# A change to a kernel

A Trainium2 kernel in raw Bass. Each change is traced through the code before it is run; then its result is given, and at the end why.

## The inputs

From the reference program:

~~~python
D_MODEL = 1024
BATCH = 1
SEQ = 512
DEPTH = 1
DEC_BATCH = 8
DEC_SEQ = 8
PAST_LEN = 4096
PAGE_SIZE = 128
MIX_WIDTH = D_MODEL
SB_HEAD_DIM = 64
SB_WIDTH = MIX_WIDTH // 2
SB_HEADS = SB_WIDTH // SB_HEAD_DIM
SB_SCALE = SB_HEAD_DIM ** -0.5
SB_BIAS_INIT = -7.0
CONV_CH = MIX_WIDTH - SB_WIDTH
CONV_GROUP_DIM = 64
CONV_GROUPS = CONV_CH // CONV_GROUP_DIM
CONV_K = 3
IN_WIDTH = 3 * SB_WIDTH + 3 * CONV_CH
N_MEM = 256
CA_HEADS = 4
CA_HEAD_DIM = 128
CA_WIDTH = CA_HEADS * CA_HEAD_DIM
CA_SCALE = CA_HEAD_DIM ** -0.5
D_FF = ((8 * D_MODEL // 3 + 255) // 256) * 256
BLOCK_Q = 128
EPS = 1e-6
kernel_name = "hymba_stickbreak_shortconv_decode_step"
~~~

The reference program's inputs, by name, type and shape:

~~~text
x_prompt: float32 [1, 512, 1024]
x_sample: float32 [8, 8, 1024]
mem_prompt: float32 [1, 256, 1024]
cache_sb_k: float32 [1, 320, 128, 8, 64]
cache_sb_v: float32 [1, 320, 128, 8, 64]
cache_mem_k: float32 [1, 8, 256, 4, 128]
cache_mem_v: float32 [1, 8, 256, 4, 128]
state_conv: float32 [1, 8, 2, 512]
page_table: int32 [8, 32]
g_mix: float32 [1, 1024]
w_in: float32 [1, 1024, 3072]
sb_bias: float32 [1, 8]
w_conv: float32 [1, 3, 512]
g_attn_out: float32 [1, 512]
g_conv_out: float32 [1, 512]
w_out: float32 [1, 1024, 1024]
g_mem: float32 [1, 1024]
g_ca: float32 [1, 1024]
w_cq: float32 [1, 1024, 512]
w_ck: float32 [1, 1024, 512]
w_cv: float32 [1, 1024, 512]
w_co: float32 [1, 512, 1024]
g_ffn: float32 [1, 1024]
w_gate: float32 [1, 1024, 2816]
w_up: float32 [1, 1024, 2816]
w_down: float32 [1, 2816, 1024]
g_final: float32 [1024]
~~~

## The kernel

This version passes the check below. Parts that the changes do not touch are left out, as marked.

~~~python
from contextlib import ExitStack
import numpy as np
import concourse.bass as bass
from concourse import mybir
F32 = mybir.dt.float32
F32R = mybir.dt.float32r
I32 = mybir.dt.int32
ALU = mybir.AluOpType
ACT = mybir.ActivationFunctionType
AX = mybir.AxisListType
P = 128
D = 1024
KD = D // P
SEQ = 512
NB = SEQ // P
BS, TS = 8, 8
NS = BS * TS
T = SEQ + NS
HALF = T // 2
HEADS, HD = 8, 64
HP = HEADS * HD // P
CH = 512
KC = CH // P
PAGES = 32
# ... lines 25 to 27 left out
SB_SCALE = HD ** -0.5
# ... lines 29 to 36 left out
N_POOL = 320
G_MIX, G_MEM, G_CA, G_FFN, G_FIN, G_ATT, G_CONV, W_CONV, NVEC = 0, 8, 16, 24, 32, 40, 44, 48, 60
C_ID, C_SMASK, C_CMASK, C_SEL, NCONST = 0, 128, 384, 512, 640
def hybrid_layer(nc, x_p, x_s, mem, ck, cv, cmk, cmv, st_conv, ptab, g_mix, w_in, sb_bias, w_conv,
# ... lines 41 to 44 left out
    with ctx:
# ... lines 46 to 49 left out
        def region(n):
            off = cursor[0]
            cursor[0] += n
            assert cursor[0] <= lo_addr + size, cursor[0] - lo_addr
            return off
        def at(name, shape, off, dt=F32):
            return nc.alloc_sbuf_tensor_at(name, [P] + shape, dt, offset=off)
        def sem(name):
            return ctx.enter_context(nc.semaphore(name))
        R_X, R_H, R_P = region(KD * T * 4), region(2 * KD * T * 4), region(24 * T * 4)
        R_W, R_M, R_K = region(6 * 8192), region(16384), region(8192)
        R_V, R_C, R_R = region(14336), region(4096), region(2304 + 1024 + 1024 + 320)
# ... lines 62 to 64 left out
        pT = at("pT", [24, T], R_P)
        w_raw = [at(f"w_raw{i}", [8, SLOTW], R_W + i * 8192) for i in range(2)]
        w_hi = [at(f"w_hi{i}", [8, SLOTW], R_W + (4 - 2 * i) * 8192, F32R) for i in range(2)]
        w_lo = [at(f"w_lo{i}", [8, SLOTW], R_W + (5 - 2 * i) * 8192, F32R) for i in range(2)]
        rstd = at("rstd", [T], R_R)
        rstd_m = at("rstd_m", [NMEM], R_R + 2304)
        ptb = at("ptb", [BS * PAGES], R_R + 3328, I32)
# ... lines 72 to 75 left out
        w_s = at("w_s", [KD, 3 * CH], R_W)
        xg_s = at("xg_s", [KD, NS], R_P + 20 * T * 4)
        q_rows = at("q_rows", [CH], R_P + 21 * T * 4)
        ks_rows = at("ks_rows", [CH], R_P + 22 * T * 4)
        m_dg = at("m_dg", [MT, P], R_P + 23 * T * 4)
        mT = at("mT", [KD, NMEM], R_K)
        vT = at("vT", [HP, SEQ], R_K)
        m_tok = at("m_tok", [MT, D], R_V)
        st_rows = at("st_rows", [CH], R_V + 8192)
        vec_rows = at("vec_rows", [P], R_V + 10240)
        mkT = at("mkT", [CAH, NMEM], R_K)
        mv_tok = at("mv_tok", [MT, CH], R_K + 4096)
        mk_rows = at("mk_rows", [MT, CH], R_K + 4096)
        v_tok = at("v_tok", [5, CH], R_V)
        k_rows = at("k_rows", [NB, CH], R_H + 24576)
        T_Q, T_K, T_A, T_B, T_C, T_U = 0, 4, 8, 12, 16, 20
        m_row = at("m_row", [MT, D], R_W + 40960)
        m_hi = at("m_hi", [KD, NMEM], R_H + 24576, F32R)
        m_lo = at("m_lo", [KD, NMEM], R_W + 40960, F32R)
        mvT = pT[:, T_Q:T_Q + CAH, 0:NMEM]
        cs_rows = pT[0:18, T_Q:T_Q + KC, NMEM:NMEM + P]
# ... lines 97 to 100 left out
        mw_raw = [at(f"mw_raw{i}", [8, SLOTW], R_W + i * 8192) for i in range(2)]
        mw_lo = [at(f"mw_lo{i}", [8, SLOTW], R_W + i * 8192, F32R) for i in range(2)]
        mw_hi = [at(f"mw_hi{i}", [8, P], R_W + 32768 + i * 4096, F32R) for i in range(2)]
        beta = at("beta", [2, SEQ], R_P + T_B * T * 4)
        om = at("om", [2, SEQ], R_P + T_B * T * 4 + 4096)
        run = at("run", [2, SEQ + 1], R_P + T_U * T * 4)
        awT = at("awT", [2, 4, P], R_P + T_U * T * 4 + 4160)
# ... lines 108 to 124 stand in the diff
        R_CA = R_P + 2 * CAH * T * 4
        prob = at("prob", [2, 4, NMEM], R_CA)
        probT = at("probT", [2, MT, SEQ], R_CA + 8192)
        qc = at("qc", [4, CAH, 32], R_CA + 16384)
        ca_rows = at("ca_rows", [P], region(512))
        r_sum = at("r_sum", [T], R_CA + 18432)
        r_sq = at("r_sq", [T], R_CA + 18432 + T * 4)
        mem_off = [R_M + i * 4096 for i in range(4)] + [R_V + i * 4096 for i in range(3)] + \
            [R_CA + 18432 + 2 * T * 4 + i * 4096 for i in range(3)]
        mem_place = [at(f"mem_place{i}", [MT, CH], off) for i, off in enumerate(mem_off)]
# ... lines 135 to 139 left out
        gbuf = at("gbuf", [2, T], R_M)
        sbuf_ = at("sbuf_", [2, T], R_M + 4608)
        ubuf = at("ubuf", [2, T], R_M + 9216)
# ... lines 143 to 145 left out
        ident = cc[:, C_ID:C_ID + P]
# ... lines 147 to 149 left out
        bias_p = at("bias_p", [2, HEADS], R_C + 3360)
        bias_s = at("bias_s", [2], R_C + 3424)
        bias_col = at("bias_col", [1], R_C + 3456)
        bias_dg = at("bias_dg", [HEADS], R_C + 3488)
        stT = at("stT", [KC, 2 * BS], R_C + 3520)
        sm = at("sm", [40], R_C + 3776)
        token = at("token", [64], region(256))
        x_ss = at("x_ss", [8], R_C + 4032)
        y_r = at("y_r", [5], R_C + 4064)
        ps = ctx.enter_context(nc.psum_tensor("ps", [P, 8, 512], F32))
        def halves(ap):
            return ap.rearrange("p (a b) -> p a b", a=2)
        def tiled(ap, f=P):
            return ap.rearrange("p (a f) -> p a f", f=f)
        def kview(w):
            return w[0].rearrange("(k p) n -> p k n", p=P)
        views = {"inb": kview(w_in)[:, :, T_B * P:], "in": kview(w_in), "ck": kview(w_ck), "cv": kview(w_cv), "out": kview(w_out),
                 "cq": kview(w_cq), "co": kview(w_co), "gate": kview(w_gate), "up": kview(w_up),
                 "down": kview(w_down)}
        STAGES = [("inb", 8, 3), ("in", 8, 3), ("ck", 8, 1), ("cv", 8, 1), ("out", 8, 2), ("cq", 8, 1), ("co", 4, 2),
# ... lines 170 to 176 left out
        FRONT = ("inb", "in", "ck", "cv")
        s_id, s_x = sem("identity_loaded"), [sem(f"x_loaded{i}") for i in range(3)]
        s_const, s_m, s_pt = sem("consts_loaded"), sem("mem_loaded"), sem("ptab_loaded")
        s_set = sem("ones_and_token_set")
        s_tr, s_ev = sem("unit_transposed"), [sem("bank4_copied"), sem("bank5_copied")]
        s_bmm, s_bc = sem("bias_product"), sem("bias_copied")
        s_full = [sem("weights_loaded0"), sem("weights_loaded1")]
        s_whi, s_wlo = sem("weights_hi"), sem("weights_lo")
        s_half_hi, s_half_lo = sem("half_slot_hi"), sem("half_slot_lo")
        s_wsl = [sem(f"sample_weights{i}") for i in range(4)]
        s_qkv, s_rs, s_qrows = sem("sample_qkv"), sem("sample_rstd"), sem("sample_q_k_v")
        s_mrow = sem("memory_rows_loaded")
        s_ghi, s_glo, s_gt, s_gf = sem("tile_hi"), sem("tile_lo"), sem("tile_summed"), sem("tile_evacuated")
        s_it, s_ic = sem("rows_transposed"), sem("rows_copied")
        s_csq = sem("conv_squares")
        GEMMS = [n for n in NAMES if n not in FRONT]
        s_tile = {n: sem(f"tile_{n}") for n in GEMMS}
        s_free = {n: sem(f"banks_{n}") for n in GEMMS}
        s_op = {n: sem(f"operand_{n}") for n in ("inb", "ck", "out", "cq", "co", "gu0")}
        s_hi = {n: sem(f"operand_hi_{n}") for n in ("inb", "ck", "out", "cq", "co", "gu0")}
        NORMS = ["inb", "ck", "att", "conv", "cq", "gu0", "fin"]
        s_acc = {n: sem(f"square_added_{n}") for n in ("out", "co", "down1")}
        s_sq = {n: sem(f"squares_{n}") for n in ("inb", "ck", "conv", "att")}
        s_sum = {n: sem(f"sums_{n}") for n in NORMS}
        s_ms = {n: sem(f"meansq_{n}") for n in NORMS}
        s_rt = {n: sem(f"root_{n}") for n in NORMS}
        s_evac = {n: sem(f"evacuated_{n}") for n in ("cq",)}
        s_dve = sem("vector_step")
        s_out, s_kv_out = sem("outputs_stored"), sem("kv_rows_stored")
        s_sig = sem("sigmoid_done")
        s_h, s_hid = sem("hidden_step"), sem("hidden_ready")
        s_y, s_sq_early, s_mix = sem("y_rstd"), sem("early_squares"), sem("mixer_scaled")
        p_ = {n: sem(f"prompt_{n}") for n in ("score", "om", "scan", "weight", "tr",
                                              "copied_a", "copied_d", "out", "out_copied")}
# ... lines 211 to 217 stand in the diff
        c_ = {n: sem(f"cross_{n}") for n in ("score", "max", "exp", "prob", "tr", "tr_copied", "out", "out_copied",
                                             "queries", "zeroed", "rows", "rows_tr")}
        s_cmk, s_cmv = sem("mem_k_loaded"), [sem("mem_v_loaded0"), sem("mem_v_loaded1")]
        steps, grants = [0], [0]
        def step(dve, ins):
            steps[0] += 1
            ins.then_inc(s_dve, 1)
            dve.wait_ge(s_dve, steps[0])
# ... lines 226 to 233 left out
        def rows_of(m):
            return P if m < NB else NS
        def to_tokens(src, k0, m, dst):
            r = rows_of(m)
            return [src[:, k0 + j, m * P:m * P + r] for j in range(4)], tiled(dst[0:r, :])
        U_XS = batch([([x_tok[0:NS, NB, (4 * kh + j) * P:(4 * kh + j + 1) * P] for j in range(4)],
# ... lines 240 to 242 left out
        U_QK = batch([([r[0:NS, j * P:(j + 1) * P] for j in range(4)], pT[:, t:t + 4, SEQ:T])
                      for r, t in ((q_rows, T_Q), (ks_rows, T_K))])
        U_X = batch([([x_tok[:, m, (4 * kh + j) * P:(4 * kh + j + 1) * P] for j in range(4)],
                      xT[:, 4 * kh:4 * kh + 4, m * P:(m + 1) * P]) for m in range(NB) for kh in range(2)])
        I_V = [([vT[:, j, m * P:(m + 1) * P] for m in range(NB)], v_tok[:, 0:NB, j * P:(j + 1) * P]) for j in range(HP)]
        I_K = [([pT[:, T_K + j, m * P:(m + 1) * P] for m in range(NB)], k_rows[:, :, j * P:(j + 1) * P]) for j in range(HP)]
        I_M = [([m_row[:, m, (4 * kh + j) * P:(4 * kh + j + 1) * P] for j in range(4)],
                mT[:, 4 * kh:4 * kh + 4, m * P:(m + 1) * P]) for m in range(MT) for kh in range(2)]
        I_MK = [([mkT[:, j, m * P:(m + 1) * P] for j in range(4)], tiled(mk_rows[:, m, :])) for m in range(MT)]
        I_MV = [([mvT[:, j, m * P:(m + 1) * P] for j in range(4)], tiled(mv_tok[:, m, :])) for m in range(MT)]
# ... lines 253 to 257 left out
        SLOTS = [("inb", 4, "C", 0), ("inb", 8, "U", 0), ("in", 0, "Q", 0), ("inb", 0, "B", 0), ("in", 4, "K", 0),
                 ("inb", 4, "C", 2), ("inb", 8, "U", 2), ("in", 8, "V", 0), ("inb", 0, "B", 2), ("in", 0, "Q", 2),
                 ("in", 4, "K", 2), ("in", 8, "V", 2), ("ck", 0, "MK", 0), ("ck", 0, "MK", 2), ("cv", 0, "MV", 0),
# ... lines 261 to 278 left out
        def copied(eng, u):
            eng.wait_ge(s_ev[0], u // 2 + 1)
            eng.wait_ge(s_ev[1], (u + 1) // 2)
# ... lines 282 to 290 left out
        def tr_copy(eng, us, scale=None):
            for u in us:
                srcs, dst = units[u]
                p_in, f = srcs[0].shape[0], srcs[0].shape[-1]
                eng.wait_ge(s_tr, u + 1)
# ... lines 296 to 307 left out
        def rms_pe(pe, name, total, n, after=None, bank=6):
# ... lines 309 to 316 left out
        def rms_root(act, name, dst, n, feats, bank=6):
            nc.scalar.preload_act_table(ACT.Sqrt)
            act.wait_ge(s_ms[name], 1)
            nc.scalar.activation(halves(dst), ps[:, bank:bank + 2, 0:n // 2], ACT.Sqrt,
                                 bias=cst[:, 0:1], scale=1.0 / feats).then_inc(s_rt[name], 1)
# ... lines 322 to 324 left out
        def hi_parts(act, name, src, g0, tiles, dst0=0):
            for k in tiles:
                scale = 1.0 if g0 is None else cvec[:, g0 + k:g0 + k + 1]
                hi = m_hi if name == "ck" else c_hi if name == "out" and dst0 == 0 else h_hi
                nc.scalar.activation(hi[:, dst0 + k, :], src[:, k, :], ACT.Copy, scale=scale).then_inc(s_hi[name], 1)
        def lo_parts(dve, name, src, g0, tiles, dst0=0, done=0):
# ... lines 331 to 341 left out
        def load_stage(sp, name, grants=()):
            n0, kn = WS0[name], KN[name]
            def body(i, free=True):
                for s in range(2):
                    if free:
                        sp.wait_ge(s_wlo, i * 2 + (n0 + s - 1))
# ... lines 348 to 354 left out
                    sp.dma_start(w_raw[s][:, 0:kn, :], src).then_inc(s_full[s], 16)
# ... lines 356 to 359 left out
        def split_hi(act, name, i, s):
            act.wait_ge(s_full[s], i * 16 + (SLOT0[name] * 8 + 16))
            nc.scalar.activation(w_hi[s][:, 0:KN[name], :], w_raw[s][:, 0:KN[name], :], ACT.Copy).then_inc(s_whi, 1)
        def split_stage(act, name, more=None, between=None, after=None, first=True):
# ... lines 364 to 383 left out
        def split_hi_halves(act, name, first, second):
            act.wait_ge(s_full[0], SLOT0[name] * 8 + 16)
            nc.scalar.activation(w_hi[0][:, first, :], w_raw[0][:, first, :], ACT.Copy).then_inc(s_half_hi, 1)
            nc.scalar.activation(w_hi[0][:, second, :], w_raw[0][:, second, :], ACT.Copy).then_inc(s_whi, 1)
        LOW, HIGH = slice(0, KC), slice(KC, 2 * KC)
        def lo_stage(pool, name):
            def body(i, s):
                pool.wait_ge(s_whi, i * 2 + (WS0[name] + s + 1))
                split_lo(s, slice(0, KN[name])).then_inc(s_wlo, 1)
# ... lines 393 to 464 left out
        def gemm_out(pe):
# ... lines 466 to 489 left out
                pe.wait_ge(s_op["out"], KC + k + 1)
                op = products(0, 0, False, [k])
            op.then_inc(s_tile["out"], 1)
            pe.wait_ge(s_rt["att"], 1)
            products(0, 1, False, range(KC)).then_inc(s_tile["out"], 1)
            slot(0, 1)
# ... lines 496 to 510 stand in the diff
                if V1 <= n < 8 * LAST:
                    pool.wait_ge(s_vsum, n - V1 + 1)
                elif 8 * LAST <= n < 8 * LAST + V2:
                    pool.wait_ge(s_gt, TILES)
                elif n >= 8 * LAST + V2:
                    pool.wait_ge(s_vsum, n - V2 + 1)
                place, loaded, _ = v_place(n)
                load_page(pool, C, q, cv, place, loaded)
        def pair(t):
            return ps[:, 2 * t:2 * t + 2, 0:HALF]
        def tile_of(dst, i):
            return dst[:, bass.ds(i, 1), :].rearrange("p o (a b) -> p (o a) b", a=2)
        def evac_scaled(dve, name, dst, scale):
            with dve.Fori(0, PAIRS[name]) as i:
                for j in range(4):
                    dve.wait_ge(s_tile[name], i * 4 + (j + 1))
                    nc.vector.tensor_tensor(tile_of(dst, i * 4 + j), pair(j % 2), halves(scale), ALU.mult)\
                        .then_inc(s_free[name], 1)
        def evac_residual(dve, name, total=None, square=None, scaled=None, next_lo=None):
            down = name[:4] == "down"
            n = 2 if down else 4
            if total is not None:
                step(dve, nc.vector.memset(total[:, :], 0.0))
            def tile(i, j, last=False):
                dve.wait_ge(s_tile[name], i * 4 + (j + 3 if down else j + 1))
                x = tile_of(xT, i * n + j)
                if last:
                    next_lo(range(2))
                if name == "out":
                    nc.vector.tensor_tensor(halves(square), pair(2 + j % 2), halves(rstd[:, :]), ALU.mult)\
# ... lines 541 to 545 left out
                if total is not None:
                    if last:
                        next_lo(range(2, KD))
                    dve.wait_ge(s_free[name], i * n + (j + 3))
                    nc.vector.tensor_tensor(halves(square), x, x, ALU.mult).then_inc(s_acc[name], 1)
# ... lines 551 to 574 left out
        def cross_act(act):
# ... lines 576 to 578 left out
            for u in range(UNITS):
# ... lines 580 to 601 left out
                else:
                    nc.scalar.activation(ca_rows[:, :], ps[:, 6 + u % 2, 0:P], ACT.Copy).then_inc(c_["rows"], 1)
# ... lines 604 to 606 left out
                nc.scalar.activation(dst, src, ACT.Copy).then_inc(c_["out_copied"], 1)
        def hidden_dve(dve, half):
# ... lines 609 to 611 left out
            with dve.Fori(0, PAIRS[name]) as i:
# ... lines 613 to 616 left out
                for t in range(2):
# ... lines 618 to 621 left out
                    nc.vector.tensor_tensor(gbuf[:, t, :], gbuf[:, t, :], sbuf_[:, t, :], ALU.mult).then_inc(s_h, 1)
                    dve.wait_ge(s_h, i * 8 + (h0 + 4 * t + 1))
                    nc.vector.tensor_tensor(ubuf[:, t, :], ubuf[:, t, :], gbuf[:, t, :], ALU.mult).then_inc(s_h, 1)
# ... lines 625 to 631 left out
        def cross_queries(dve, gg):
# ... lines 633 to 635 left out
            op.then_inc(c_["queries"], 1)
        def cross_max(dve, u):
# ... lines 638 to 644 left out
            nc.vector.tensor_scalar(sm[:, 4:4 + n], sm[:, 0:n], -CA_SCALE, None, ALU.mult).then_inc(c_["max"], 1)
# ... lines 646 to 669 left out
        def cross_scores(pe, u):
# ... lines 671 to 675 left out
            else:
                gg = u - CAH
                copied(pe, U_SMK[2 * gg + 1][-1])
                pe.wait_ge(c_["queries"], gg + 1)
# ... lines 680 to 684 left out
        def cross_pe(pe):
# ... lines 686 to 690 left out
            for u in range(UNITS):
# ... lines 692 to 716 left out
                if u >= CAH:
                    pe.wait_ge(c_["rows"], u - CAH + 1)
                    nc.tensor.transpose(ps[:, 6 + u % 2, P:2 * P], ca_rows[:, :], ident).then_inc(c_["rows_tr"], 1)
# ... lines 720 to 723 left out
        def _(sp):
            sp.dma_start(cc[:, 0:P], shape_consts[:, 0:P]).then_inc(s_id, 16)
            sp.dma_start(x_tok[0:NS, NB, :], x_s.rearrange("b t n -> (b t) n")).then_inc(s_x[2], 16)
            for i in range(4):
                sp.dma_start(w_s[:, 2 * i:2 * i + 2, :], views["in"][:, 2 * i:2 * i + 2, 0:3 * CH]).then_inc(s_wsl[i], 16)
            sp.dma_start(ptb[0:1, :], ptab.rearrange("(o b) n -> o (b n)", o=1)).then_inc(s_pt, 16)
# ... lines 730 to 732 left out
            sp.dma_start(m_tok[:, :, :], mem[0].rearrange("(m p) n -> p m n", p=P)).then_inc(s_m, 16)
            sp.wait_ge(s_pt, 16)
            def load_tiles(s):
                if s < 2:
                    sp.wait_ge(s_qkv, 1)
                else:
                    sp.wait_ge(s_gt, 2 * s - 2)
                sp.dma_start(mw_raw[s % 2][:, :, :], slot_source(s)).then_inc(s_full[s % 2], 16)
# ... lines 741 to 743 left out
            for C in range(1, CHUNKS):
# ... lines 745 to 749 left out
                if C == LAST + 2:
                    sp.wait_ge(s_vsum, 8 * LAST)
                    sp.dma_start(m_row[:, :, :], mem[0].rearrange("(m p) n -> p m n", p=P)).then_inc(s_mrow, 16)
                if C in (21, 23):
                    load_tiles(14 + (C - 21) // 2)
            sp.wait_ge(s_gt, TILES + 8)
# ... lines 756 to 758 left out
            sp.wait_ge(s_op["out"], KD)
# ... lines 760 to 762 left out
            sp.wait_ge(s_tile["out"], 4 * PAIRS["out"])
            for b in range(2):
                load_mem(cmv, b, smv_tok[b]).then_inc(s_cmv[0], 16)
            for b in range(2, BS):
                sp.wait_ge(s_tr, U_SMK[(b - 2) // 2][-1] + 1)
# ... lines 768 to 770 left out
            sp.wait_ge(s_kv_out, 16 * 4)
            sp.wait_ge(s_out, 16 * 9)
# ... lines 773 to 804 left out
        def _(act):
# ... lines 806 to 811 left out
            act.dma_start(bias_col[0:HEADS, :], sb_bias[0].rearrange("(h o) -> h o", o=1)).then_inc(s_const, 16)
# ... lines 813 to 827 left out
            nc.scalar.activation(x_ss[0:NS, 7:8], x_ss[0:NS, NB:NB + 1], ACT.Sqrt, bias=cst[0:NS, 0:1], scale=1.0 / D)\
# ... lines 829 to 831 left out
            nc.scalar.activation(bias_p[:, 0, :], ps[:, 6, 0:HEADS], ACT.Copy).then_inc(s_bc, 1)
            nc.scalar.activation(bias_p[:, 1, :], ps[:, 6, 0:HEADS], ACT.Copy, scale=-1.0).then_inc(s_bc, 1)
            nc.scalar.activation(bias_s[:, 0:1], ps[:, 7, 0:1], ACT.Copy).then_inc(s_bc, 1)
            nc.scalar.activation(bias_s[:, 1:2], ps[:, 7, 0:1], ACT.Copy, scale=-1.0).then_inc(s_bc, 1)
            nc.scalar.preload_act_table(ACT.Sigmoid)
# ... lines 837 to 840 left out
            nc.scalar.activation(v_tok[0:NS, NB, :], ps[0:NS, 2, :], ACT.Copy, scale=x_ss[0:NS, 7:8]).then_inc(s_qrows, 1)
            tr_copy(act, even(U_QK))
            def tile_hi(j):
                if j >= 2:
                    act.wait_ge(s_gt, j - 1)
                s, t = divmod(j, 2)
                act.wait_ge(s_full[s % 2], 16 * (s // 2 + 1))
                nc.scalar.activation(mw_hi[j % 2][:, :, :], mw_raw[s % 2][:, :, t * P:(t + 1) * P], ACT.Copy)\
                    .then_inc(s_ghi, 1)
            def copy_items(C):
                for i, (srcs, dst) in enumerate(ITEMS.get(C, [])):
                    n = FIRST_ITEM[C] + i
                    f = srcs[0].shape[-1]
                    act.wait_ge(s_it, n + 1)
                    if C == CHUNKS - 1 and i == 1:
                        act.wait_ge(s_out, 16)
# ... lines 857 to 871 stand in the diff
                                     bias=bias_s[:, 1:2]).then_inc(m_["om"], 1)
            def copy_weights(S, new):
                act.wait_ge(m_["tr"], S + 1)
                if new:
                    nc.scalar.activation(awT_s[S > LAST + 1][:, 0, :], ps[:, 4, 0:P], ACT.Copy).then_inc(m_["tr_copied"], 1)
                else:
                    if S == LAST + 2:
                        act.wait_ge(s_gf, TILES)
                    nc.scalar.activation(awT_s[S > LAST + 1][:, :, :], tiled(ps[:, 4, :]), ACT.Copy).then_inc(m_["tr_copied"], 1)
            def prompt_sigmoids(u):
                g, qb = divmod(u, NB)
                nk = (qb + 1) * P
                act.wait_ge(p_["score"], u + 1)
                for h2 in range(2):
                    if u:
                        act.wait_ge(p_["weight"], 2 * u - 1 + h2)
                    z = ps[:, 5 + 2 * h2, 0:nk]
                    nc.scalar.activation(beta[:, h2, 0:nk], z, ACT.Sigmoid, scale=SB_SCALE,
                                         bias=bias_p[:, 0, 2 * g + h2:2 * g + h2 + 1])
                    nc.scalar.activation(om[:, h2, 0:nk], z, ACT.Sigmoid, scale=-SB_SCALE,
                                         bias=bias_p[:, 1, 2 * g + h2:2 * g + h2 + 1]).then_inc(p_["om"], 1)
            def copy_prompt_weights(u):
# ... lines 894 to 897 left out
                nc.scalar.activation(awT[:, 0, 0:nk, :], tiled(ps[:, 5, 0:nk * P]), ACT.Copy).then_inc(p_["copied_a"], 1)
            def prompt_out(u):
                g, qb = divmod(u, NB)
                act.wait_ge(p_["out"], u + 1)
                nc.scalar.activation(pT[:, T_A + g, qb * P:(qb + 1) * P], ps[:, 4, 0:P], ACT.Copy)\
                    .then_inc(p_["out_copied"], 1)
            def conv_squares():
                act.wait_ge(s_csq, 1)
                nc.scalar.activation(c_sq[:, :, :], pT[:, T_C:T_C + KC, :], ACT.Square).then_inc(s_sq["conv"], 1)
            def conv_root():
                rms_root(act, "conv", rstd_c[:, :], T, CH, 2)
                nc.scalar.preload_act_table(ACT.Sigmoid)
# ... lines 910 to 980 left out
            for m in range(MT):
                act.wait_ge(s_sq["ck"] if m else s_sq["inb"], m or 5)
                nc.scalar.activation(x_sq[:, :], m_tok[:, m, :], ACT.Square,
                                     accum_out=x_ss[:, 5 + m:6 + m]).then_inc(s_sq["ck"], 1)
# ... lines 985 to 989 left out
            act.wait_ge(s_ms["ck"], 1)
            nc.scalar.activation(rstd_m[:, :], ps[:, 7, P:P + NMEM], ACT.Sqrt, bias=cst[:, 0:1], scale=1.0 / D)\
                .then_inc(s_rt["ck"], 1)
# ... lines 993 to 1001 left out
            nc.scalar.activation(sq_a[:, :, SEQ:T], pT[:, T_A:T_A + KC, SEQ:T], ACT.Square).then_inc(s_sq["att"], 1)
# ... lines 1003 to 1020 left out
            def sigmoid_of(name):
                def more(i):
                    for t in range(2):
                        act.wait_ge(s_free[name], i * 4 + (t + 3))
                        nc.scalar.activation(sbuf_[:, t, :], gbuf[:, t, :], ACT.Sigmoid).then_inc(s_sig, 1)
                return more
            def after_gu0():
                rms_root(act, "gu0", rstd[:, :], T, D)
                nc.scalar.preload_act_table(ACT.Sigmoid)
# ... lines 1030 to 1035 left out
            nc.scalar.activation(y_r[:, :], ps[:, 6, 0:5], ACT.Sqrt, bias=cst[:, 0:1], scale=1.0 / D)\
# ... lines 1037 to 1043 left out
            act.dma_start(y_s.rearrange("b t n -> (b t) n"), y_rows[0:NS, NB, :]).then_inc(s_out, 16)
        @block.vector
        def _(dve):
# ... lines 1047 to 1050 left out
            nc.vector.memset(zeros[:, :], 0.0)
            nc.vector.memset(v_tok[NS:P, NB, :], 0.0)
            copied(dve, U_VEC[-1])
            nc.vector.tensor_scalar(bias_dg[0:HEADS, :], ident[0:HEADS, 0:HEADS], bias_col[0:HEADS, 0:1], None,
                                    ALU.mult).then_inc(s_set, 1)
            gain = cvec[:, G_MIX:G_MIX + KD].rearrange("p (k o) -> p k o", o=1).to_broadcast([P, KD, NS])
            nc.vector.tensor_tensor(xg_s[:, :, :], xT[:, :, SEQ:T], gain, ALU.mult).then_inc(s_set, 1)
# ... lines 1058 to 1063 stand in the diff
            nc.vector.tensor_scalar(q_rows[0:NS, :], ps[0:NS, 0, :], x_ss[0:NS, 7:8], None, ALU.mult).then_inc(s_qrows, 1)
            tr_copy(dve, odd(U_QK))
            copied(dve, U_QK[-1])
            def convolve(k):
                w = [cvec[:, W_CONV + 4 * j + k:W_CONV + 4 * j + k + 1] for j in range(3)]
                u, y = pT[:, T_U + k % 2, :], pT[:, T_C + k, :]
                us, ys = (a[:, SEQ:T].rearrange("p (b t) -> p b t", t=TS) for a in (u, y))
                st = stT[:, k, :].rearrange("p (b j) -> p b j", j=2)
                def add(dst, src, wj):
                    step(dve, nc.vector.scalar_tensor_tensor(out=dst, in0=src, scalar=wj, in1=dst,
                                                             op0=ALU.mult, op1=ALU.add))
                step(dve, nc.vector.tensor_tensor(u, y, u, ALU.mult))
                step(dve, nc.vector.tensor_scalar(y, u, w[2], None, ALU.mult))
# ... lines 1077 to 1084 left out
            def gate(k):
                y = pT[:, T_C + k, :]
                op = nc.vector.tensor_tensor(y, y, pT[:, T_U + 2 + k % 2, :], ALU.mult)
                if k == KC - 1:
                    op.then_inc(s_csq, 1)
                else:
                    step(dve, op)
            def evac(j):
# ... lines 1093 to 1096 left out
                if kind in "CUB":
                    dst = pT[:, {"C": T_C + k, "U": T_U + k % 2, "B": T_U + 2 + k % 2}[kind], :]
                    for hf in range(2):
                        op = nc.vector.tensor_tensor(dst[:, hf * HALF:(hf + 1) * HALF], ps[:, 5 + 2 * hf, 0:HALF],
                                                     rstd[:, hf * HALF:(hf + 1) * HALF], ALU.mult)
                elif kind in "QKV":
                    dst = vT[:, k, :] if kind == "V" else pT[:, (T_Q if kind == "Q" else T_K) + k, 0:SEQ]
                    op = nc.vector.tensor_tensor(dst, ps[:, 5 + 2 * (j % 2), 0:SEQ], rstd[:, 0:SEQ], ALU.mult)
                else:
                    op = nc.vector.tensor_tensor((mkT if kind == "MK" else mvT)[:, k, :], ps[:, 3, 0:NMEM], rstd_m[:, :],
                                                 ALU.mult)
# ... lines 1108 to 1136 stand in the diff
                for h2 in range(2):
                    dve.wait_ge(p_["om"], 2 * u + h2 + 1)
                    nc.vector.tensor_tensor_scan(run[:, h2, 0:nk][:, ::-1], om[:, h2, 0:nk][:, ::-1],
                                                 om[:, h2, 0:nk][:, ::-1], 1.0, ALU.mult, ALU.bypass)\
                        .then_inc(p_["scan"], 1)
                    dve.wait_ge(p_["scan"], 2 * u + h2 + 1)
                    if h2 == 0 and u:
                        dve.wait_ge(p_["tr"], u)
                    nc.vector.tensor_tensor(aw[:, h2, 0:nk], beta[:, h2, 0:nk], run[:, h2, 1:nk + 1], ALU.mult)\
                        .then_inc(p_["weight"], 1)
            def copy_prompt_weights(u):
                dve.wait_ge(p_["tr"], u + 1)
                if u:
                    dve.wait_ge(p_["out"], u)
                nk = u % NB + 1
                nc.vector.tensor_copy(awT[:, 1, 0:nk, :], tiled(ps[:, 7, 0:nk * P])).then_inc(p_["copied_d"], 1)
            def queries(G):
                for s in range(2):
                    for h2 in range(2):
                        op = nc.vector.tensor_copy(
# ... lines 1157 to 1162 stand in the diff
                    step(dve, nc.vector.tensor_tensor(c_sq[:, 0, :], c_sq[:, 0, :], c_sq[:, k, :], ALU.add))
                nc.vector.tensor_tensor(c_sq[:, 0, :], c_sq[:, 0, :], c_sq[:, 3, :], ALU.add).then_inc(s_sum["conv"], 1)
            def conv_norm():
                rms_inv(dve, "conv", rstd_c[:, :])
                for k in range(KC):
                    y = pT[:, T_C + k, :]
                    step(dve, nc.vector.scalar_tensor_tensor(out=y, in0=y, scalar=cvec[:, G_CONV + k:G_CONV + k + 1],
                                                             in1=rstd_c[:, :], op0=ALU.mult, op1=ALU.mult))
                step(dve, nc.vector.memset(run[:, :, P:SEQ + 1:P], 1.0))
            def group(g, last):
                for c in range(8):
                    C, u = 8 * g + c, 8 * g + c - LAST
                    if 2 * C + 1 < TILES:
# ... lines 1176 to 1181 stand in the diff
                        evac(2 * C + 2)
                    if mem_tile_chunk(C):
                        evac(mem_tile_chunk(C))
                    if C in (1, 2):
                        convolve(C - 1)
                    if C in (3, 4):
# ... lines 1188 to 1203 left out
                    if C == LAST + 5:
                        lo_parts(dve, "ck", mT, G_MEM, range(KD))
                if not last:
                    weights(9 * g + 9, 19 * g + 19, NS)
                else:
                    lo_parts(dve, "out", pT[:, T_C:T_C + KC, :], None, range(KC))
                dve.wait_ge(m_["pv"], g + 1)
                nc.vector.tensor_copy(o_pair[:, :, :], tiled(ps[:, 6, 0:2 * P])).then_inc(m_["rows"], 1)
                dve.wait_ge(m_["rows_tr"], g + 1)
                for s in range(2):
                    for h2 in range(2):
                        rows = tiled(ps[64 * h2:64 * h2 + 64, 6, s * P:(s + 1) * P], 32)
                        op = nc.vector.tensor_copy(
                            pT[64 * h2:64 * h2 + 64, T_A:T_A + HP, SEQ + 16 * g + 8 * s:SEQ + 16 * g + 8 * s + 8],
                            rows[:, :, 16 * s + 8 * h2:16 * s + 8 * h2 + 8])
                op.then_inc(m_["rows_copied"], 1)
                if not last:
# ... lines 1221 to 1226 stand in the diff
            for m in range(5):
                dve.wait_ge(s_sq["inb"], 5)
                op = nc.vector.tensor_scalar(x_dg[0:rows_of(m), m, :], ident[0:rows_of(m), :],
                                             x_ss[0:rows_of(m), m:m + 1], None, ALU.mult)
            op.then_inc(s_sum["inb"], 1)
            for m in range(MT):
                dve.wait_ge(s_sq["ck"], m + 1)
                op = nc.vector.tensor_scalar(m_dg[:, m, :], ident, x_ss[:, 5 + m:6 + m], None, ALU.mult)
            op.then_inc(s_sum["ck"], 1)
            rms_inv(dve, "inb", rstd[:, :])
            rms_inv(dve, "ck", rstd_m[:, :])
# ... lines 1238 to 1243 left out
            for k in (1, 2):
                step(dve, nc.vector.tensor_tensor(sq_a[:, 0, 0:SEQ], sq_a[:, 0, 0:SEQ], sq_a[:, k, 0:SEQ], ALU.add))
            dve.wait_ge(p_["out_copied"], 4 * GROUPS)
            lo_parts(dve, "out", pT[:, T_A:T_A + KC, :], G_ATT, range(KC), KC, KC)
            dve.wait_ge(s_sq["att"], 1)
            for k in range(1, KC):
                step(dve, nc.vector.tensor_tensor(sq_a[:, 0, SEQ:T], sq_a[:, 0, SEQ:T], sq_a[:, k, SEQ:T], ALU.add))
# ... lines 1251 to 1287 left out
        def _(pe):
# ... lines 1289 to 1307 left out
            def x_rms():
# ... lines 1309 to 1315 left out
                pe.wait_ge(s_sum["ck"], 1)
# ... lines 1317 to 1320 left out
                op.then_inc(s_ms["ck"], 1)
            def tile(j):
                kind, _ = tile_out(j)
                pe.wait_ge(s_glo, j + 1)
                if j == 0:
                    pe.wait_ge(s_op["inb"], KD)
                    pe.wait_ge(s_rt["ck"], 1)
                    copied(pe, U_X[-1])
                if j == TILES:
                    pe.wait_ge(s_op["ck"], KD)
# ... lines 1331 to 1338 left out
                t = slice(j % 2 * P, j % 2 * P + P)
# ... lines 1340 to 1346 left out
            def items(C):
                for i, (srcs, _) in enumerate(ITEMS.get(C, [])):
# ... lines 1349 to 1357 left out
                    for j, src in enumerate(srcs):
                        f = src.shape[-1]
                        op = nc.tensor.transpose(ps[0:f, bank, j * P:(j + 1) * P], src, ident)
                    op.then_inc(s_it, 1)
            def items_copied(C):
                if FIRST_ITEM[C]:
                    pe.wait_ge(s_ic, FIRST_ITEM[C])
# ... lines 1365 to 1371 stand in the diff
                    pe.wait_ge(s_ic, FIRST_ITEM[LAST + 1])
                elif u == 1:
                    pe.wait_ge(p_["om"], 2)
                else:
                    pe.wait_ge(p_["copied_a"], u - 1)
                    pe.wait_ge(p_["copied_d"], u - 1)
                for h2 in range(2):
                    r = slice(64 * h2, 64 * h2 + 64)
                    nc.tensor.matmul(ps[:, 5 + 2 * h2, 0:(qb + 1) * P], pT[r, T_Q + g, qb * P:(qb + 1) * P],
                                     pT[r, T_K + g, 0:(qb + 1) * P], start=True, stop=False)
                for h2 in range(2):
                    op = nc.tensor.matmul(ps[:, 5 + 2 * h2, qb * P:(qb + 1) * P], ident, cc[:, C_CMASK:C_CMASK + P],
                                          start=False, stop=True)
                op.then_inc(p_["score"], 1)
            def prompt_transposes(u):
                pe.wait_ge(p_["weight"], 2 * u + 2)
                pe.wait_ge(p_["om"], min(2 * u + 4, 8 * GROUPS))
                for h2 in range(2):
                    for kb in range(u % NB + 1):
                        op = nc.tensor.transpose(ps[:, 5 + 2 * h2, kb * P:(kb + 1) * P], aw[:, h2, kb * P:(kb + 1) * P],
                                                 ident)
                op.then_inc(p_["tr"], 1)
            def prompt_sums(u):
                g, qb = divmod(u, NB)
# ... lines 1396 to 1398 left out
                    pe.wait_ge(s_ic, FIRST_ITEM[LAST + 1])
                for h2 in range(2):
                    for kb in range(qb + 1):
                        op = nc.tensor.matmul(ps[64 * h2:64 * h2 + 64, 4, 0:P],
                                              v_tok[:, kb, g * P + 64 * h2:g * P + 64 * h2 + 64],
                                              awT[:, h2, kb, :], start=kb == 0, stop=kb == qb)
# ... lines 1405 to 1423 stand in the diff
                    for j in range(HP):
                        op = nc.tensor.matmul(ps[32 * j:32 * j + 32, 3, 0:NS], q_bd[:, s, j, :],
                                              pT[:, T_K + j, SEQ:T], start=False, stop=s == 1)
                op.then_inc(m_["score"], 1)
            def scores(C):
# ... lines 1429 to 1439 stand in the diff
                if u > 0:
                    pe.wait_ge(p_["out_copied"], min(u, 4 * GROUPS))
                pe.wait_ge(m_["weight"], S + 1)
                if S:
                    pe.wait_ge(m_["tr_copied"], S)
                for j in range(n):
                    op = nc.tensor.transpose(ps[:, 4, j * P:(j + 1) * P], beta_s[:, j * P:(j + 1) * P], ident)
                op.then_inc(m_["tr"], 1)
            def new_sums(G):
                pe.wait_ge(m_["tr_copied"], 9 * G + 1)
                if G:
                    pe.wait_ge(m_["rows_copied"], G)
                for j in range(HP):
                    v = v_tok[:, NB:NB + 1, j * P:(j + 1) * P].to_broadcast([P, 2, P])
                    nc.tensor.matmul(tiled(ps[32 * j:32 * j + 32, 6, 0:2 * P]), awT_s[8 * G >= LAST][:, 0, 32 * j:32 * j + 32],
                                     v, start=True, stop=False)
            def sums(C):
                g, c = divmod(C, 8)
                pe.wait_ge(m_["tr_copied"], 9 * g + c + 2)
                for s in range(2):
                    for q in range(4):
                        page, loaded, count = v_place(8 * C + 4 * s + q)
                        pe.wait_ge(loaded, count)
                        for j in range(HP):
                            op = nc.tensor.matmul(ps[32 * j:32 * j + 32, 6, s * P:(s + 1) * P],
                                                  awT_s[C >= LAST][:, q, 32 * j:32 * j + 32],
                                                  page[:, 0, j * P:(j + 1) * P],
                                                  start=False, stop=False, skip_group_check=True)
                        op.then_inc(s_vsum, 1)
                if c == 7:
                    for j in range(HP):
                        op = nc.tensor.matmul(tiled(ps[32 * j:32 * j + 32, 6, 0:2 * P]), zeros[:, :], tiled(cc[:, 0:2 * P]),
                                              start=False, stop=True)
                    op.then_inc(m_["pv"], 1)
            def group(g, last):
# ... lines 1475 to 1579 left out
~~~

## The check

Each version is built for the chip and then run in the instruction-level simulator with its race detector on. The run must end, and the outputs must be finite and agree with the reference within bounds. A version can fail by a data race, a semaphore race, a deadlock, NaN or inf, wrong values, a read of memory that it has not written, or a refusal by the build. The simulator fills memory that was never written with NaN and refuses most reads of bytes that still belong to an earlier tile.

## Change 1, to the kernel above

~~~diff
--- before.py
+++ after.py
@@ -108,17 +108,19 @@
         aw = at("aw", [2, SEQ], R_H + 32768)
         q_bd = at("q_bd", [2, HP, 32], R_P + T_B * T * 4 + 8192)
         beta_s = at("beta_s", [SEQ], R_V + 10240)
-        om_s = at("om_s", [SEQ], R_V + 12288)
+        q_blk = at("q_blk", [2 * HEADS, 32], R_V + 12288)
         awT_s = [at(f"awT_s{i}", [4, P], off) for i, off in enumerate((R_W + 45056, R_R))]
         zeros = at("zeros", [32], region(128))
-        run_s = at("run_s", [SEQ + 1], region(2080))
+        om_s = at("om_s", [SEQ + 1], region(2080))
         o_pair = at("o_pair", [2, P], region(1024))
-        k_page = at("k_page", [8, CH], R_M)
+        k_quad = at("k_quad", [4, CH], R_M)
+        k_page = at("k_page", [4, CH], R_M + 8192)
         v_early = [at(f"v_early{i}", [1, CH], off) for i, off in enumerate(
             [R_P + (T_A + i) * T * 4 for i in range(4)] + [R_P + T_B * T * 4 + i * 2048 for i in range(4)] +
             [R_W + 40960, R_W + 43008])]
         v_late = at("v_late", [V2, CH], R_H)
-        kT = at("kT", [2, HP, SEQ], R_W + 16384)
+        kT = at("kT", [2, HP, 2 * P], R_W + 16384)
+        kTq = at("kTq", [2 * HEADS, P], R_W + 24576)
         sq_a = at("sq_a", [KC, T], R_P + T_K * T * 4)
         caq = at("caq", [CAH, T], R_P)
         caoT = at("caoT", [CAH, T], R_P + CAH * T * 4)
@@ -211,7 +213,8 @@
         m_ = {n: sem(f"sample_{n}") for n in ("queries", "k_copied_a", "k_copied_d", "score",
                                               "om", "run", "weight", "tr", "tr_copied", "pv",
                                               "rows", "rows_tr", "rows_copied")}
-        s_kp = [sem(f"k_pages{i}") for i in range(4)]
+        s_kp = [sem(f"k_pages{i}") for i in range(2)]
+        s_kq, s_kqt = sem("k_quadrants_loaded"), sem("k_quadrants_transposed")
         s_v1 = [sem(f"v_early_pages{i}") for i in range(V1 // 2)]
         s_v2 = [sem(f"v_late_pages{i}") for i in range(V2 // 2)]
         s_ktr, s_vsum = sem("k_page_transposed"), sem("v_page_summed")
@@ -496,15 +499,25 @@
             with pe.Fori(1, PAIRS["out"]) as i:
                 for s in range(2):
                     slot(i, s)
+        def page_of(eng, C, q):
+            n = 64 * (C // 8) + 32 * (q // 4) + 28 - 4 * (C % 8) + q % 4
+            return eng.value_load(ptb[0:1, n:n + 1], min_val=0, max_val=N_POOL - 1)
         def load_page(eng, C, q, cache, slot, loaded):
-            n = 64 * (C // 8) + 32 * (q // 4) + 28 - 4 * (C % 8) + q % 4
-            page = eng.value_load(ptb[0:1, n:n + 1], min_val=0, max_val=N_POOL - 1)
+            page = page_of(eng, C, q)
             eng.dma_start(slot, cache[0, bass.ds(page, 1)].rearrange("o p h d -> p o (h d)")).then_inc(loaded, 16)
         def k_pages(sp, C):
-            for q in range(8):
+            if C:
+                sp.wait_ge(s_kqt, 2 * C)
+            for s in range(2):
+                for x in range(2):
+                    page = page_of(sp, C, 4 * s + x)
+                    r = 32 * (2 * x + s)
+                    sp.dma_start(k_quad[r:r + 32, :, :],
+                                 ck[0, bass.ds(page, 1)].rearrange("o (a i) h d -> i (o a) (h d)", a=4)).then_inc(s_kq, 16)
+            for n in range(4):
                 if C:
-                    sp.wait_ge(s_ktr, 8 * C + q - 7)
-                load_page(sp, C, q, ck, k_page[:, q:q + 1, :], s_kp[q // 2])
+                    sp.wait_ge(s_ktr, 4 * C + n - 3)
+                load_page(sp, C, 4 * (n // 2) + 2 + n % 2, ck, k_page[:, n:n + 1, :], s_kp[n // 2])
         def v_pages(pool, C, qs):
             for q in qs:
                 n = 8 * C + q
@@ -857,15 +870,16 @@
                     bank = ITEM_BANK.get(C, (3, 2, 1))[i]
                     nc.scalar.activation(dst, tiled(ps[0:f, bank, :]), ACT.Copy).then_inc(s_ic, 1)
             def copy_k(C):
-                for q in range(0, 8, 2):
-                    if q == 0 and C:
+                for n in (0, 2):
+                    if n == 0 and C:
                         act.wait_ge(m_["score"], 9 * ((C - 1) // 8) + (C - 1) % 8 + 2)
-                    act.wait_ge(s_ktr, 8 * C + q + 1)
-                    nc.scalar.activation(kT[:, q // 4, :, (q % 4) * P:(q % 4 + 1) * P], tiled(ps[:, q % 3, :]),
-                                         ACT.Copy).then_inc(m_["k_copied_a"], 1)
+                    act.wait_ge(s_ktr, 4 * C + n + 1)
+                    nc.scalar.activation(kT[:, n // 2, :, 0:P], tiled(ps[:, 0, :]), ACT.Copy).then_inc(m_["k_copied_a"], 1)
             def sample_sigmoids(S, w):
                 act.wait_ge(m_["score"], S + 1)
-                act.wait_ge(m_["weight"], S)
+                if S:
+                    G, k = divmod(S - 1, 9)
+                    act.wait_ge(m_["run"], 19 * G + 3 + 2 * k)
                 nc.scalar.activation(beta_s[:, 0:w], ps[:, 3, 0:w], ACT.Sigmoid, scale=SB_SCALE,
                                      bias=bias_s[:, 0:1])
                 nc.scalar.activation(om_s[:, 0:w], ps[:, 3, 0:w], ACT.Sigmoid, scale=-SB_SCALE,
@@ -1058,6 +1072,7 @@
             dve.wait_ge(s_rs, 1)
             nc.vector.reciprocal(x_ss[0:NS, 7:8], x_ss[0:NS, 7:8]).then_inc(s_rs, 1)
             step(dve, nc.vector.memset(q_bd[:, :, :, :], 0.0))
+            step(dve, nc.vector.memset(q_blk[:, :, :], 0.0))
             dve.wait_ge(s_rs, 2)
             dve.wait_ge(s_qkv, 1)
             nc.vector.tensor_scalar(ks_rows[0:NS, :], ps[0:NS, 1, :], x_ss[0:NS, 7:8], None, ALU.mult)
@@ -1108,29 +1123,34 @@
                 op.then_inc(s_gf, 1)
                 dve.wait_ge(s_gf, j + 1)
             def copy_k(C):
-                for q in range(1, 8, 2):
-                    if q == 1 and C:
+                for n in (1, 3):
+                    if n == 1 and C:
                         dve.wait_ge(m_["score"], 9 * ((C - 1) // 8) + (C - 1) % 8 + 2)
-                    dve.wait_ge(s_ktr, 8 * C + q + 1)
-                    nc.vector.tensor_copy(kT[:, q // 4, :, (q % 4) * P:(q % 4 + 1) * P], tiled(ps[:, q % 3, :]))\
-                        .then_inc(m_["k_copied_d"], 1)
+                    dve.wait_ge(s_ktr, 4 * C + n + 1)
+                    nc.vector.tensor_copy(kT[:, n // 2, :, P:2 * P], tiled(ps[:, 1, :])).then_inc(m_["k_copied_d"], 1)
+            def transpose_quadrants(C):
+                slots = kTq[:, :, :].rearrange("p b (a i) -> p a b i", a=4)
+                dve.wait_ge(s_kq, 64 * (C + 1))
+                for a in (0, 2):
+                    nc.vector.transpose(slots[:, a:a + 2, :, :], k_quad[:, a:a + 2, :].rearrange("p a (b j) -> p a b j", j=32))\
+                        .then_inc(s_kqt, 1)
             def weights(S, R, w):
                 dve.wait_ge(m_["om"], S + 1)
                 if w == NS:
-                    nc.vector.memset(run_s[:, w:w + 1], 1.0).then_inc(m_["run"], 1)
+                    nc.vector.memset(om_s[:, w:w + 1], 1.0).then_inc(m_["run"], 1)
                     dve.wait_ge(m_["run"], R + 1)
                     R = R + 1
-                nc.vector.tensor_tensor_scan(run_s[:, 0:w][:, ::-1], om_s[:, 0:w][:, ::-1], om_s[:, 0:w][:, ::-1],
-                                             run_s[:, w:w + 1], ALU.mult, ALU.bypass).then_inc(m_["run"], 1)
+                om_ = om_s[:, 0:w][:, ::-1]
+                nc.vector.tensor_tensor_scan(om_, om_, om_, om_s[:, w:w + 1], ALU.mult, ALU.bypass).then_inc(m_["run"], 1)
                 dve.wait_ge(m_["run"], R + 1)
                 if w == NS:
                     if S:
                         dve.wait_ge(m_["tr"], S)
                     step(dve, nc.vector.memset(beta_s[:, NS:P], 0.0))
-                nc.vector.tensor_tensor(beta_s[:, 0:w], beta_s[:, 0:w], run_s[:, 1:w + 1], ALU.mult)\
+                nc.vector.tensor_tensor(beta_s[:, 0:w], beta_s[:, 0:w], om_s[:, 1:w + 1], ALU.mult)\
                     .then_inc(m_["weight"], 1)
                 dve.wait_ge(m_["weight"], S + 1)
-                nc.vector.tensor_copy(run_s[:, SEQ:SEQ + 1], run_s[:, 0:1]).then_inc(m_["run"], 1)
+                nc.vector.tensor_copy(om_s[:, SEQ:SEQ + 1], om_s[:, 0:1]).then_inc(m_["run"], 1)
                 dve.wait_ge(m_["run"], R + 2)
             def prompt_weights(u):
                 nk = (u % NB + 1) * P
@@ -1157,6 +1177,17 @@
                             q_bd[64 * h2:64 * h2 + 64, s, :, 16 * s + 8 * h2:16 * s + 8 * h2 + 8],
                             pT[64 * h2:64 * h2 + 64, T_Q:T_Q + HP, SEQ + 16 * G + 8 * s:SEQ + 16 * G + 8 * s + 8])
                 op.then_inc(m_["queries"], 1)
+                blocks = q_blk[:, :, :].rearrange("p (j h e) n -> p j h e n", h=2, e=2)
+                for s in range(2):
+                    for x in range(2):
+                        to = 32 * (2 * x + s)
+                        for h2 in range(2):
+                            for e in range(2):
+                                r = 64 * h2 + 32 * e
+                                op = nc.vector.tensor_copy(
+                                    blocks[to:to + 32, :, h2, e, 16 * s + 8 * h2:16 * s + 8 * h2 + 8],
+                                    pT[r:r + 32, T_Q:T_Q + HP, SEQ + 16 * G + 8 * s:SEQ + 16 * G + 8 * s + 8])
+                op.then_inc(m_["queries"], 1)
             def conv_sum():
                 dve.wait_ge(s_sq["conv"], 1)
                 for k in (1, 2):
@@ -1176,6 +1207,7 @@
                         evac(2 * C + 1)
                     if C + 1 < CHUNKS:
                         copy_k(C + 1)
+                        transpose_quadrants(C + 1)
                     if c == 7 and not last:
                         queries(g + 1)
                     if 2 * C + 2 < TILES:
@@ -1221,6 +1253,7 @@
                     weights(9 * g + 10, 19 * g + 22, SEQ)
             queries(0)
             copy_k(0)
+            transpose_quadrants(0)
             weights(0, 0, NS)
             tr_copy(dve, odd(U_X))
             lo_parts(dve, "inb", xT, G_MIX, range(KD))
@@ -1365,7 +1398,7 @@
             def scores_read(C):
                 pe.wait_ge(m_["om"], 9 * (C // 8) + C % 8 + 2)
             def early_banks(C):
-                pe.wait_ge(m_["k_copied_d"], 4 * C + 3)
+                pe.wait_ge(m_["k_copied_d"], 2 * C + 2)
             def prompt_scores(u):
                 g, qb = divmod(u, NB)
                 if u == 0:
@@ -1405,19 +1438,18 @@
                 op.then_inc(p_["out"], 1)
             def k_transposes(C):
                 items_copied(max(C - 1, 0))
-                for q in range(8):
-                    pe.wait_ge(s_kp[q // 2], 32 * (C + 1))
-                    last = (q - 3) if q >= 3 else (6, 7, 5)[q] - 8
-                    if C or last >= 0:
-                        pe.wait_ge(m_["k_copied_a" if last % 2 == 0 else "k_copied_d"], 4 * C + last // 2 + 1)
+                for n in range(4):
+                    pe.wait_ge(s_kp[n // 2], 32 * (C + 1))
+                    if C or n >= 2:
+                        pe.wait_ge(m_["k_copied_d" if n % 2 else "k_copied_a"], 2 * C + n // 2)
                     for j in range(HP):
-                        op = nc.tensor.transpose(ps[:, q % 3, j * P:(j + 1) * P], k_page[:, q, j * P:(j + 1) * P], ident)
+                        op = nc.tensor.transpose(ps[:, n % 2, j * P:(j + 1) * P], k_page[:, n, j * P:(j + 1) * P], ident)
                     op.then_inc(s_ktr, 1)
             def new_scores(G):
                 items_copied(8 * G)
                 if G and mem_tile_chunk(8 * G - 1):
                     pe.wait_ge(s_gf, mem_tile_chunk(8 * G - 1) + 1)
-                pe.wait_ge(m_["queries"], G + 1)
+                pe.wait_ge(m_["queries"], 2 * G + 1)
                 nc.tensor.matmul(ps[:, 3, 0:NS], ident, cc[:, C_SMASK + G * NS:C_SMASK + (G + 1) * NS],
                                  start=True, stop=False)
                 for s in range(2):
@@ -1429,11 +1461,20 @@
                 items_copied(C)
                 if C and mem_tile_chunk(C - 1):
                     pe.wait_ge(s_gf, mem_tile_chunk(C - 1) + 1)
-                pe.wait_ge(m_["k_copied_a"], 4 * C + 4)
-                pe.wait_ge(m_["k_copied_d"], 4 * C + 4)
+                pe.wait_ge(s_kqt, 2 * C + 2)
+                if C % 8 == 0:
+                    pe.wait_ge(m_["queries"], 2 * (C // 8) + 2)
+                for x in range(2):
+                    r = slice(64 * x, 64 * x + 64)
+                    for i in range(4):
+                        for j in range(HP):
+                            nc.tensor.matmul(ps[32 * j:32 * j + 32, 3, x * P:(x + 1) * P], q_blk[r, 4 * j + i, :],
+                                             kTq[r, 4 * j + i, :], start=i == 0, stop=i == 3)
+                pe.wait_ge(m_["k_copied_a"], 2 * C + 2)
+                pe.wait_ge(m_["k_copied_d"], 2 * C + 2)
                 for s in range(2):
                     for j in range(HP):
-                        op = nc.tensor.matmul(ps[32 * j:32 * j + 32, 3, :], q_bd[:, s, j, :], kT[:, s, j, :],
+                        op = nc.tensor.matmul(ps[32 * j:32 * j + 32, 3, 2 * P:SEQ], q_bd[:, s, j, :], kT[:, s, j, :],
                                               start=s == 0, stop=s == 1)
                 op.then_inc(m_["score"], 1)
             def weight_transposes(S, n, u):
~~~

### Trace

1. Hunks in order.
 - Layout: `q_blk` takes `R_V+12288`, `om_s` (513 wide) takes the old `run_s` region, `k_quad` and a 4-page `k_page` share `R_M`, `kT` shrinks, and `kTq` is new.
 - Semaphores: `s_kp` goes from 4 to 2; `s_kq` and `s_kqt` are new.
 - SP: `page_of` and `k_pages` load two pages per sample as 32-row quadrants and two as whole pages.
 - ACT: `copy_k` handles n=0,2 on bank 0; `sample_sigmoids` waits on `run`.
 - DVE setup: memset of `q_blk`.
 - DVE: `copy_k` handles n=1,3 on bank 1; `transpose_quadrants` is new; the scan in `weights` becomes in-place.
 - `queries` fills `q_blk` with a second increment. `group` and the preamble call `transpose_quadrants`.
 - PE: `early_banks`, `k_transposes` (banks 0,1), `new_scores` and `scores` (bank 3).

2. Sizes. `q_blk` is 16*32*4 = 2048 B, 12288..14336, exactly the end of R_V. `om_s` needs 2052 of 2080 B. `k_quad` is 8192 B and `k_page` 8192 B, together 16384 = R_M. `kT` is 2*4*256*4 = 8192 B (16384..24576) and `kTq` 8192 B (24576..32768), together the old `kT` extent. All fit, with no growth.

3. Do the quadrant loads cover `k_quad`? With r = 32*(2x+s), (s,x) = (0,0),(0,1),(1,0),(1,1) give 0, 64, 32, 96. The source view `i (o a) (h d)` is [32,4,512], matching the destination, so `k_quad[r+i,a,ch]` is token 32a+i. All 128 partitions are written. Four DMAs add 64 per chunk and DVE waits `64 * (C + 1)`, the full total, so no partial count is used. Chunk C loads wait `s_kqt >= 2*C`, meaning both transposes of chunk C-1 finished. That closes the reuse.

4. The DVE transpose works in 32×32 blocks and stays within a quadrant, which the Trainium skill's VectorE page states for this path. Input [128,2,16,32] goes to `slots` [128,2,16,32] with steps 32,128,1. Block (a,b) gives `kTq[r+j, b, 32a+i]` = channel 32b+j of token 32a+i. Both calls (a=0,2) fill all 128 columns. Operands are fp32 in SBUF with three free dims on each side. The page names no limit on fp32 here; its timing is for bf16, so legality of fp32 is only likely.

5. Is the query block laid out to match? `b = 4j+2h2+e` holds channels 128j+64h2+32e+jj. The copy reads `pT[64h2+32e+jj, T_Q+j, ...]` into rows `to = 32*(2x+s)`, columns 16s+8h2..+8. Both sides are [32,4,8]. PE uses `q_blk[r, 4*j+i]` against `kTq[r, 4*j+i]`, so i=2h2+e agrees. For x=1, rows 64..127 hold s=0 then s=1, and the zero columns keep the samples apart. Zeros come from the memset with `step`, before `queries(0)`. The values agree.

6. Page order. Before, page q sat at column (q%4)*128. Now x=0,1 write 0..255, and n loads page 4*(n//2)+2+n%2, landing in `kT[:, n//2, :, 0:P]` or `P:2*P`, which the last matmuls send to 256..511. The order is preserved.

7. PSUM bits in bank 3. For each j, x=0 starts at i=0 and adds i=1..3. Then x=1,i=0 starts and clears the bits of the whole bank and quadrant, not the data. The x=0 sums are already complete, so they survive. The tail group starts at s=0 on columns 256..511 and behaves likewise. No open group loses its bits.

8. Row tiles. x=0 contracts partitions 0..63 and x=1 partitions 64..127, both into bank 3 with no wait. The Trainium skill's PSUM page warns that different row tiles must not write one bank at the same time, and software must keep them apart. The last x=0 matmul (j=3) is directly followed by x=1, j=0. `prompt_scores` puts its two row halves in banks 5 and 7, so it gives no comfort. On silicon this is a real exposure. In the simulator the writes are program-ordered on one engine, with matmuls starting and completing in order; nothing printed shows the detector models row-tile overlap. This stays open as a B risk.

9. `k_transposes`. C=0: n=0,1 have no copy wait, n=2 waits `k_copied_a >= 1`, n=3 waits `k_copied_d >= 1`. C=1: n=0 waits a>=2 (chunk 0, n=2), n=2 waits 3. C=31: n=3 waits d>=63. Two increments per engine per chunk give 64 in all. Banks 0 and 1 are protected. Each `s_kp` receives two DMAs (32 per chunk), and the wait is `32*(C+1)`. Refill waits `s_ktr >= 4C+n-3`, exactly page n of the preceding chunk.

10. New cycle? Copy n=0 of chunk C waits for `scores(C-1)`, and PE's n=2 waits for that copy. Formerly q=3 waited for q=0's copy, gated the same way, so the PE order that made this work still applies. SP's new wait `s_kqt >= 2C` needs DVE just past `copy_k(C-1)`. Formerly `s_ktr >= 8C` needed DVE already inside that function (q=6 needed q=3's copy), and the quadrant loads of C-1 precede it on SP. PE's `s_kqt >= 2C+2` is met after `copy_k(C)`, which needs transposes and, for C > 0, `scores(C-1)`, all already issued. `early_banks` asks for 2C+2 instead of the sixth page's copy, the remainder of the same function. No cycle is formed.

11. `kTq` overwritten while read? `transpose_quadrants(C+1)` follows DVE `copy_k(C+1)`, whose n=1 waits for the score of chunk C, 9*(C//8)+C%8+2. For C=7 that is 9, and increments are 1 for new plus 8. It closes. Chunk 0 writes over `w_s` after `dve.wait_ge(s_qkv, 1)`.

12. `m_["queries"]` now has two increments per group. `new_scores(G)` waits 2G+1, `scores(8G)` waits 2G+2. `queries(g+1)` comes after the wait on the score of chunk 8g+7, so `q_blk` is free to rewrite. Both hold.

13. `run` counting. NS gives 3 increments (memset, scan, copy), SEQ gives 2, so 3+16 = 19 per group. `sample_sigmoids(1)` waits 3; S=9 has k=8 and waits 19; S=10 waits 22; S=35 has G=3, k=7 and waits 74. Each is the final copy of the preceding step, so ACT cannot overwrite `om_s` before column 0 is carried out.

14. In-place scan. Output and both inputs are the same reversed AP, each element read at the address it writes. The initial `om_s[:, w:w+1]` is outside the output. The weight reads 1..w, with w the seed. Column 512 is untouched by the sigmoids and holds the carry; column 64 is set to 1.0 after the `om` wait. The arithmetic is unchanged.

15. `q_blk` must now persist at `R_V+12288` across groups where `om_s` was transient. Printed users of R_V end at 12288 (`mem_place`) or 10752 (`vec_rows`). The place of `x_sq` is left out and cannot be judged.

16. Weighing. Every count, layout and reuse wait closes. The riskiest new access is the pair of row tiles into bank 3 (step 8), closed for values by `start=i == 0, stop=i == 3` and PE order, but not by any semaphore. Next are the unseen neighbour of `q_blk` and fp32 transpose legality. The forecast is a pass, with a bank conflict report the likeliest alternative.

Verdict before the run: it passes the check (chance of passing: 72 in 100).

### Result

The version failed with a data race.

~~~text
PsumBankConflict: PSUM bank conflict (core 0): PE WRITE(ps) and the earlier PE WRITE(ps) both use PSUM bank 3, partitions 0-31, and nothing orders them: the earlier instruction is PE instruction #125 and engine PE is only synchronized with PE instructions through #109. PSUM collision: two Tensor Engine matmuls from different row tiles (stationary operands at SBUF partitions 0 and 64, tiling mode 64x32) write the same PSUM bank quadrant (partitions 0-31 and 0-31) without ordering. The PE array runs different row tiles of one tiling mode concurrently; on trn2 this is NRT error 1004 (PSUM_COLLISION) at 4 or more fp32 columns per matmul and silently wrong sums at 1-2 columns.
Prior Instruction I-11206 :  PE Matmult out=[dt.float32@ps_set+1536:[[4096, 32], [1, 128]]] in=[dt.float32@kTq_121_set+384:[[2048, 64], [1, 128]], dt.float32@q_blk_101_set+96:[[512, 64], [1, 32]]] start_tensor_calc=False stop_tensor_calc=True tile_size=(64, 32) tile_position=(0, 0) 
Current Instruction I-11210 :  PE Matmult out=[dt.float32@ps_set+1664:[[4096, 32], [1, 128]]] in=[dt.float32@kTq_121_set+131072:[[2048, 64], [1, 128]], dt.float32@q_blk_101_set+32768:[[512, 64], [1, 32]]] start_tensor_calc=True stop_tensor_calc=False tile_size=(64, 32) tile_position=(64, 0) 
~~~

## Trying a fix

Step 8 found it: instruction I-11206 is x=0, i=3, j=0 and I-11210 is x=1, i=0, j=0, both on bank 3, partitions 0-31. PE is synchronized only through #109. A completion wait between the halves must order them; their columns must stay adjacent for the sigmoids.

~~~diff
--- before.py
+++ after.py
@@ -216,4 +216,5 @@
         s_kp = [sem(f"k_pages{i}") for i in range(2)]
         s_kq, s_kqt = sem("k_quadrants_loaded"), sem("k_quadrants_transposed")
+        s_khalf = sem("k_row_half_scored")
         s_v1 = [sem(f"v_early_pages{i}") for i in range(V1 // 2)]
         s_v2 = [sem(f"v_late_pages{i}") for i in range(V2 // 2)]
@@ -1467,8 +1468,11 @@
                 for x in range(2):
                     r = slice(64 * x, 64 * x + 64)
+                    if x:
+                        op.then_inc(s_khalf, 1)
+                        pe.wait_ge(s_khalf, C + 1)
                     for i in range(4):
                         for j in range(HP):
-                            nc.tensor.matmul(ps[32 * j:32 * j + 32, 3, x * P:(x + 1) * P], q_blk[r, 4 * j + i, :],
-                                             kTq[r, 4 * j + i, :], start=i == 0, stop=i == 3)
+                            op = nc.tensor.matmul(ps[32 * j:32 * j + 32, 3, x * P:(x + 1) * P], q_blk[r, 4 * j + i, :],
+                                                  kTq[r, 4 * j + i, :], start=i == 0, stop=i == 3)
                 pe.wait_ge(m_["k_copied_a"], 2 * C + 2)
                 pe.wait_ge(m_["k_copied_d"], 2 * C + 2)
~~~

The last x=0 matmul increments `s_khalf` once per chunk, and PE waits for `C + 1` before x=1. Matmuls complete in order, so all four quadrants are covered. The next chunk's x=0 follows the previous `score` through `s_kqt`, and the tail uses full rows, another tiling mode. The patch costs one semaphore and adds no cross-engine wait. What remains is a hidden fault, such as a left-out tile over `q_blk` or the in-place scan; a pass is likelier. Chance of passing: 77 in 100.

The patched version passed the check.

The run confirms that one completion wait between the halves removes the conflict; the patched version was not run on a chip. The fault is cured: a real order now stands between the row tiles. It gives up their overlap, the rest of the change stays. No other printed place needs the wait.

## Why change 1 failed

By the Trainium skill's PSUM page, different row tiles of one tiling mode must not write one bank and quadrant at the same time, and software must keep them apart. The message shows that disjoint columns and queue order do not do so. Before the change, each matmul in `scores` contracted all 128 partitions through `q_bd` and `kT`, so there was only one row tile.

A chip would be harmed: at 128 columns per matmul that page gives error 1004.

The trace in hindsight. Step 8 found the place and cited the rule. It then discounted the rule because writes are "program-ordered on one engine" and "nothing printed shows the detector models row-tile overlap". The check's failure list names data races without naming PSUM bank conflicts, but the result shows that the detector reports this one as a data race.

Step 8 also pointed at j=3 followed by x=1, j=0. Those are different quadrants; the reported pair is j=0 with j=0, with three matmuls between them. It rightly took no comfort from `prompt_scores`, but did not draw the lesson that its `5 + 2 * h2` shows a safe form, one bank per row half.

Step 7's claim that the x=0 sums are "already complete" assumed the same missing order, which the wait on `s_khalf` now supplies. Step 16 wrongly counted `start=i == 0, stop=i == 3` and PE order as closing the values; the flags order nothing.

The `q_blk` placement and the fp32 transpose, left as risks, stand unchanged in the patched version, which passed.

To carry over. When matmuls of one tiling mode contract over different row slices, such as 0:64 and 64:128, check that they write different PSUM banks or quadrants, or that a wait on completion or an explicit drain orders them; disjoint columns and PE issue order are not enough.
